# A change to a kernel

A Trainium2 kernel in Tile. Each change is traced through the code before it is run; then its result is given, and at the end why.

## The inputs

From the reference program:

~~~python
D_MODEL = 1024
BATCH = 1
SEQ = 512
DEPTH = 2
GRID_W = 64
CTX_LEN = 256
HEAD_DIM = 64
ROPE_BASE = 10000.0
EPS = 1e-6
NEG_INF = -1e30
Q_BLOCK = 128
MLA_HEADS = 8
MLA_NOPE = 64
MLA_ROPE = 32
MLA_V = 64
MLA_Q_RANK = 256
MLA_KV_RANK = 128
MLA_IN = MLA_Q_RANK + MLA_KV_RANK + MLA_ROPE
NA_HEADS = 8
NA_KR_MAX = 8
NA_KC = 16
NA_CB = 16
NA_KB = 2 * NA_KC
SWA_HEADS = 16
SWA_KV_HEADS = 2
SWA_WINDOW = 128
SWA_BLOCK = 128
D_FF = (-(-8 * D_MODEL // 3) + 255) // 256 * 256
EVEN_IN = MLA_IN + 3 * NA_HEADS * HEAD_DIM
EVEN_OUT = MLA_HEADS * MLA_V + NA_HEADS * HEAD_DIM
ODD_IN = (SWA_HEADS + 2 * SWA_KV_HEADS) * HEAD_DIM
ODD_OUT = SWA_HEADS * HEAD_DIM
N_EVEN = (DEPTH + 1) // 2
N_ODD = DEPTH // 2
kernel_name = 'hybrid_mla_natten_swa_dit'
_drawn_inputs = setup_inputs
def setup_inputs(seed: int = 0) -> dict:
    key = jax.random.key(seed)
    ks = jax.random.split(key, 20)
    nrm = jax.random.normal
    f32 = jnp.float32
    return {
        'x': nrm(ks[0], (BATCH, SEQ, D_MODEL), f32),
        'c': nrm(ks[1], (BATCH, D_MODEL), f32),
        'ctx': nrm(ks[2], (BATCH, CTX_LEN, D_MODEL), f32),
        'c_ctx': nrm(ks[3], (D_MODEL,), f32),
        'mod_w': nrm(ks[4], (DEPTH, D_MODEL, 6 * D_MODEL), f32) * (0.5 * D_MODEL ** -0.5),
        'mod_b': nrm(ks[5], (DEPTH, 6 * D_MODEL), f32) * 0.02,
        'even_w_in': nrm(ks[6], (N_EVEN, D_MODEL, EVEN_IN), f32) * D_MODEL ** -0.5,
        'mla_q_norm': 1.0 + 0.02 * nrm(ks[7], (N_EVEN, MLA_Q_RANK), f32),
        'mla_kv_norm': 1.0 + 0.02 * nrm(ks[8], (N_EVEN, MLA_KV_RANK), f32),
        'mla_w_q_up': nrm(ks[9], (N_EVEN, MLA_Q_RANK, MLA_HEADS * (MLA_NOPE + MLA_ROPE)), f32) * MLA_Q_RANK ** -0.5,
        'mla_w_uk': nrm(ks[10], (N_EVEN, MLA_HEADS, MLA_KV_RANK, MLA_NOPE), f32) * MLA_NOPE ** -0.5,
        'mla_w_uv': nrm(ks[11], (N_EVEN, MLA_HEADS, MLA_KV_RANK, MLA_V), f32) * MLA_KV_RANK ** -0.5,
        'na_rel_bias': 0.2 * nrm(ks[12], (N_EVEN, NA_HEADS, 2 * NA_KR_MAX - 1, 2 * NA_KC - 1), f32),
        'even_w_out': nrm(ks[13], (N_EVEN, EVEN_OUT, D_MODEL), f32) * EVEN_OUT ** -0.5,
        'odd_w_in': nrm(ks[14], (N_ODD, D_MODEL, ODD_IN), f32) * D_MODEL ** -0.5,
        'swa_sinks': nrm(ks[15], (N_ODD, SWA_HEADS), f32),
        'odd_w_out': nrm(ks[16], (N_ODD, ODD_OUT, D_MODEL), f32) * ODD_OUT ** -0.5,
        'ffn_w_gate_up': nrm(ks[17], (DEPTH, D_MODEL, 2 * D_FF), f32) * D_MODEL ** -0.5,
        'ffn_w_down': nrm(ks[18], (DEPTH, D_FF, D_MODEL), f32) * D_FF ** -0.5,
        'final_norm': 1.0 + 0.02 * nrm(ks[19], (D_MODEL,), f32),
    }
def setup_inputs(seed=0):
    import zlib
    import numpy as np
    out = dict(_drawn_inputs(seed))
    spreads = {}
    factors = {'mla_q_norm': 8.0,
     'mla_kv_norm': 8.0,
     'na_rel_bias': 8.0,
     'swa_sinks': 28.791,
     'final_norm': 8.108}
    for name, (base, spread) in spreads.items():
        noise = np.random.default_rng([zlib.crc32(name.encode()), seed]).standard_normal(out[name].shape)
        drawn = base * np.exp(spread * noise) if base else spread * noise
        out[name] = jnp.asarray(drawn.astype(out[name].dtype))
    for name, factor in factors.items():
        out[name] = (out[name] * factor).astype(out[name].dtype)
    return out
~~~

## The kernel

This version passes the check below.

~~~python
from contextlib import ExitStack
import numpy as np
import concourse.bass as bass
from concourse import mybir
from concourse._compat import with_exitstack
F32 = mybir.dt.float32
F32R = mybir.dt.float32r
AF = mybir.ActivationFunctionType
ALU = mybir.AluOpType
AX = mybir.AxisListType
P = 128
D = 1024
KT = D // P
NL = 512
NX = 256
NT = NL + NX
GW = 64
CB = 16
NBLK = 4
EPS = 1e-6
BIG = -1e30
NFF = 22
CHUNKS = ((0, 6), (6, 6), (12, 5), (17, 5))
MLA_SCALE = 96.0 ** -0.5
LOWEST = -3.0e38
LATS = slice(0, NL)
CTXS = slice(NL, NT)
BUFS = dict(b=26, st=12, wr=3, wh=3, wl=3, p=5, ph=4, pl=4, sm=24, nb=3)
PBUFS = dict(s=4, t=2, o=1, d=1)
HALVES = (slice(0, 256), slice(256, 512))
SWAP8 = [(i // 16) * 16 + (i % 16 + 8) % 16 for i in range(32)]
SWAP16 = [(i + 16) % 32 for i in range(32)]
def span(n):
    return max(0, n - 1), min(NBLK, n + 2)
@with_exitstack
def hybrid_kernel(ctx: ExitStack, tc, I, out):
    nc = tc.nc
    sb = ctx.enter_context(tc.tile_pool(name="sb", bufs=1))
    ps = ctx.enter_context(tc.tile_pool(name="ps", bufs=1, space=bass.MemoryType.PSUM))
    dr = ctx.enter_context(tc.tile_pool(name="dr", bufs=1, space=bass.MemoryType.DRAM))
    count = [0]
    def T(tag, shape, dt=F32):
        count[0] += 1
        return sb.tile(shape, dt, tag=tag, name=f"{tag}_{count[0]}", bufs=BUFS.get(tag, 1))
    def B(dt=F32, tag="b"):
        return T(tag, [P, NT], dt)
    def PS(tag):
        count[0] += 1
        return ps.tile([P, 512], F32, tag=tag, name=f"ps{tag}_{count[0]}", bufs=PBUFS[tag])
    ring = [0]
    def PG():
        ring[0] += 1
        return PS("stsdtsod"[ring[0] % 8])
    def dma(o, i):
        return nc.sync.dma_start(f(o), f(i))
    V, S, G, PE = nc.vector, nc.scalar, nc.gpsimd, nc.tensor
    def f(ap):
        return ap.bitcast(F32) if ap.dtype == F32R else ap
    def const(name, shape, dt=F32):
        t = T(name, shape, F32)
        dma(t, I[name])
        if dt is F32:
            return t
        r = T(name + "_r", shape, dt)
        S.copy(r, t)
        return r
    cond = T("cond", [P, 2, D])
    for v in range(2):
        G.dma_start(cond[:, v, :], I["cond"][v].partition_broadcast(P))
    X = [B() for _ in range(KT)]
    for k in range(KT):
        dma(X[k][:, LATS], I["xc"][k, :, LATS])
    modb = const("modb", [P, 96])
    eps = T("eps", [P, 1])
    V.memset(eps, EPS)
    ones = T("ones", [P, P])
    V.memset(ones, 1.0)
    zeros = T("zeros", [P, 1])
    G.memset(zeros, 0.0)
    for v in range(2):
        S.activation(cond[:, v, :], cond[:, v, :], AF.Silu)
    junk = T("junk", [P, D], mybir.dt.bfloat16)
    raw, MOD = {}, {}
    def mod_tile(l, comp, m, vecs, pool=True):
        w = T("wr", [P, D])
        dma(w, I["mod_w"][l * 48 + comp * 8 + m])
        for v in vecs:
            if m == 0:
                raw[l, comp, v] = [T(f"raw{l}{comp}{v}", [P, 8]), T(f"mod{l}{comp}{v}", [P, 8])]
            r, t = (x[:, m : m + 1] for x in raw[l, comp, v])
            if v == 0 or not pool:
                V.tensor_tensor_reduce(out=junk, in0=w, in1=cond[:, v, :], op0=ALU.mult, op1=ALU.add, scale=1.0,
                                       scalar=0.0, accum_out=r)
            else:
                G.tensor_tensor(w, w, cond[:, v, :], op=ALU.mult)
                S.activation(w, w, AF.Identity, accum_out=r)
            at = l * 48 + comp * 8 + m
            V.scalar_tensor_tensor(t, r, 1.0 if comp in (1, 4) else 0.0, modb[:, at : at + 1],
                                   op0=ALU.add, op1=ALU.add)
            MOD[l, comp, v, m] = t
    todo = [(0, comp, m, (0, 1)) for comp in (2, 4, 3, 5) for m in range(8)]
    todo += [(1, comp, m, (0, 1)) for comp in (1, 0) for m in range(8)]
    todo += [(1, comp, m, (0,)) for comp in (2, 4, 3, 5) for m in range(8)]
    def bg(n=1):
        for _ in range(min(n, len(todo))):
            mod_tile(*todo.pop(0))
    def need(l, comp):
        while any(t[0] == l and t[1] == comp for t in todo):
            bg()
    def load_w(src, kt, m):
        r = T("wr", [P, kt * m])
        dma(r, src)
        h = T("wh", [P, kt, m], F32R)
        hf = h.rearrange("p k m -> p (k m)")
        S.copy(hf, r)
        lo = T("wl", [P, kt, m], F32R)
        V.tensor_tensor(lo.rearrange("p k m -> p (k m)"), r, f(hf), op=ALU.subtract)
        return h, lo
    def mm3(outs, w, mov, first=True, last=True):
        wh, wl = w
        n = len(mov)
        for o, c in outs:
            for k, (mh, ml) in enumerate(mov):
                PE.matmul(o, wh[:, k], mh[:, c], start=first and k == 0, stop=False)
                PE.matmul(o, wh[:, k], ml[:, c], start=False, stop=False)
                PE.matmul(o, wl[:, k], mh[:, c], start=False, stop=last and k == n - 1)
    def banks(cols, get, rows=P):
        return [(get()[:rows, : c.stop - c.start], c) for c in cols]
    def PQ():
        return PS("d")
    def split(src, eng=None, dst=None):
        p, n = src.shape
        h, lo = dst or (B(F32R), B(F32R))
        S.copy(h[:p, :n], src)
        (eng or V).tensor_tensor(lo[:p, :n], src, f(h[:p, :n]), op=ALU.subtract)
        return h, lo
    def rstd(srcs, nfeat, c, r, get=PQ):
        n = c.stop - c.start
        acc = B(tag="p")
        S.activation(acc[:, :n], srcs[0][:, c], AF.Square)
        for s in srcs[1:]:
            t = B(tag="p")
            S.activation(t[:, :n], s[:, c], AF.Square)
            V.tensor_tensor(acc[:, :n], acc[:, :n], t[:, :n], op=ALU.add)
        d = get()
        PE.matmul(d[:, :n], ones, acc[:, :n], start=True, stop=True)
        S.activation(acc[:, :n], d[:, :n], AF.Sqrt, bias=eps, scale=1.0 / nfeat)
        V.reciprocal(r[:, c], acc[:, :n])
    def modulate(dst, src, k, r, l, comp, v, c):
        t = B(tag="p")
        h, lo = dst
        sc, sh = MOD[l, comp + 1, v, k], MOD[l, comp, v, k]
        V.scalar_tensor_tensor(t[:, c], src[:, c], sc, r[:, c], op0=ALU.mult, op1=ALU.mult)
        S.activation(h[:, c], t[:, c], AF.Identity, bias=sh, scale=1.0)
        V.scalar_tensor_tensor(lo[:, c], t[:, c], sh, f(h[:, c]), op0=ALU.add, op1=ALU.subtract)
    def normed(src, l, comp, streams, get):
        r = B()
        res = [(B(F32R), B(F32R)) for _ in range(KT)]
        for c, v in streams:
            rstd(src, D, c, r, get)
            for k in range(KT):
                modulate(res[k], src[k], k, r, l, comp, v, c)
        return res
    def rope(dst, src, tabs, swap):
        p = src.shape[0]
        sh = T("p", [P, NT])
        V.stream_shuffle(sh[:p, :NL], src, mask=swap)
        V.tensor_tensor(dst, src, tabs[:p, 0, :], op=ALU.mult)
        G.tensor_tensor(sh[:p, :NL], sh[:p, :NL], tabs[:p, 1, :], op=ALU.mult)
        V.tensor_tensor(dst, dst, sh[:p, :NL], op=ALU.add)
    def put_v(v, kt, src):
        c = kt * P
        S.copy(v[:, c : c + 64], src)
        V.tensor_tensor(v[:, c + 64 : c + 128], src, f(v[:, c : c + 64]), op=ALU.subtract)
    def softmax(p, c, nm, extra=None):
        dn = T("sm", [P, 3])
        S.activation(p[:, c], p[:, c], AF.Exp, bias=nm, scale=-1.0, accum_out=dn[:, 0:1])
        if extra is not None:
            S.activation(dn[:, 1:2], nm, AF.Exp, bias=extra, scale=1.0)
            V.tensor_tensor(dn[:, 0:1], dn[:, 0:1], dn[:, 1:2], op=ALU.add)
        V.reciprocal(dn[:, 2:3], dn[:, 0:1])
        G.tensor_tensor(p[:, c], p[:, c], dn[:, 2:3].to_broadcast([P, c.stop - c.start]), op=ALU.mult)
    def turned(blocks):
        n = len(blocks) * P
        o = PS("t")
        for i, b in enumerate(blocks):
            PE.transpose(o[:, i * P : (i + 1) * P], b, ident)
        h, lo = T("ph", [P, 512], F32R), T("pl", [P, 512], F32R)
        S.copy(h[:, :n], o[:, :n])
        V.tensor_tensor(lo[:, :n], o[:, :n], f(h[:, :n]), op=ALU.subtract)
        return h, lo
    def weighted(o, v, ps_qk, qtiles):
        kts = sorted({kt for _, kt in ps_qk}, key=lambda kt: (kt < 4, kt))
        qtiles = list(qtiles)
        units, cur = [], []
        for kt in kts:
            qs = [q for q in qtiles if (q, kt) in ps_qk]
            if len(cur) + len(qs) > 4:
                units.append(cur)
                cur = []
            cur += [(kt, q) for q in qs]
        units.append(cur)
        for u in units:
            h, lo = turned([ps_qk[q, kt] for kt, q in u])
            i = 0
            while i < len(u):
                kt = u[i][0]
                n = sum(1 for x in u if x[0] == kt)
                c = slice((u[i][1] - qtiles[0]) * P, (u[i][1] - qtiles[0] + n) * P)
                w = v[:, kt * P : (kt + 1) * P]
                PE.matmul(o[:, c], w, h[:, i * P : (i + n) * P], start=kt == kts[0], stop=False)
                PE.matmul(o[:, c], w, lo[:, i * P : (i + n) * P], start=False, stop=kt == kts[-1])
                i += n
    def gather_out(side, o, dst):
        n = dst.shape[1]
        t = T("pl", [P, 512])
        a, b = 64 * side, 64 - 64 * side
        S.copy(t[a : a + 64, :n], o[b : b + 64, :n])
        V.tensor_tensor(dst[a : a + 64], o[a : a + 64, :n], t[a : a + 64, :n], op=ALU.add)
    def take(p, c, s, bias, start):
        nm = T("sm", [P, 1])
        V.tensor_tensor_reduce(out=p[:, c], in0=s, in1=bias, op0=ALU.add, op1=ALU.min, scale=-1.0, scalar=start,
                               accum_out=nm)
        return nm
    def latent_half(qs, scores, v, reach, bias, sink, o):
        sc = PS("s")
        for i, n in enumerate(qs):
            scores(sc[:, i * NX : (i + 1) * NX], n, CTXS)
        blocks = {}
        for i, n in enumerate(qs):
            a, z = reach(n)
            w = (z - a) * P
            s = PS("s")[:, :w]
            scores(s, n, slice(a * P, z * P))
            p = B(tag="p")
            nm = take(p, slice(w, w + NX), sc[:, i * NX : (i + 1) * NX], zeros.to_broadcast([P, NX]),
                      -LOWEST if sink is None else sink[1])
            nm = take(p, slice(0, w), s, bias(n), nm)
            softmax(p, slice(0, w + NX), nm, sink and sink[0])
            for j, kt in enumerate([*range(a, z), 4, 5]):
                blocks[n, kt] = p[:, j * P : (j + 1) * P]
        weighted(o, v, blocks, qs)
    def context_half(scores, v, o):
        sc = PS("s")
        p = B(tag="p")
        blocks = {}
        for i in range(2):
            c = slice(i * NX, (i + 1) * NX)
            scores(sc[:, c], 4 + i, CTXS)
            softmax(p, c, take(p, c, sc[:, c], zeros.to_broadcast([P, NX]), -LOWEST))
            for j in range(2):
                blocks[i, 4 + j] = p[:, i * NX + j * P : i * NX + (j + 1) * P]
        weighted(o, v, blocks, [0, 1])
    def new_q():
        return [T("st", [P, NT], F32R) for _ in range(2)]
    def new_k():
        return [(T("st", [P, NT], F32R), T("st", [P, NT], F32R)) for _ in range(2)]
    def put_q(ts, scale):
        def use(src, c):
            for side, t in enumerate(ts):
                r, x = slice(64 * side, 64 * side + 64), slice(64 - 64 * side, 128 - 64 * side)
                S.activation(t[r, c], src[r], AF.Copy, scale=scale)
                V.scalar_tensor_tensor(t[x, c], src[r], scale, f(t[r, c]), op0=ALU.mult, op1=ALU.subtract)
        return use
    def put_k(ks):
        def use(src, c):
            for side, (k1, k2) in enumerate(ks):
                r, x = slice(64 * side, 64 * side + 64), slice(64 - 64 * side, 128 - 64 * side)
                S.copy(k1[r, c], src[r])
                S.copy(k1[x, c], src[r])
                V.tensor_tensor(k2[r, c], src[r], f(k1[r, c]), op=ALU.subtract)
                V.tensor_tensor(k2[x, c], src[r], f(k1[r, c]), op=ALU.subtract)
        return use
    def put(t, rows=P):
        def use(src, c):
            S.copy(t[:rows, c], src)
        return use
    def stacked_scores(t1, ks):
        def scores(o, q, keys):
            x = t1[:, q * P : (q + 1) * P]
            PE.matmul(o, x, ks[0][:, keys], start=True, stop=False)
            PE.matmul(o, x, ks[1][:, keys], start=False, stop=True)
        return scores
    r = B()
    rstd(X, D, LATS, r, lambda: PS("t"))
    A = [(B(F32R), B(F32R)) for _ in range(KT)]
    def load_start(k):
        w = T("wr", [P, 768])
        dma(w, I["w_start"][k])
        return split(w, dst=(T("wh", [P, 768], F32R), T("wl", [P, 768], F32R)))
    def three(o, a, b, first, last):
        PE.matmul(o, a[0], b[0], start=first, stop=False)
        PE.matmul(o, a[0], b[1], start=False, stop=False)
        PE.matmul(o, a[1], b[0], start=False, stop=last)
    def start_products(k, c, ov, oqk):
        w = load_start(k)
        wv = [x[:, :512] for x in w]
        for i, o in enumerate(ov):
            tok = slice(c.start + i * P, c.start + (i + 1) * P)
            three(o, [x[:, tok] for x in A[k]], wv, k == 0, k == KT - 1)
        for i, o in enumerate(oqk):
            three(o, [x[:, 512 + i * P : 640 + i * P] for x in w], [x[:, c] for x in A[k]], k == 0, k == KT - 1)
    ov = [PS("s"), PS("s"), PS("s"), PS("o")]
    oqk = [PS("d"), PS("t")]
    for k in range(KT):
        mod_tile(0, 1, k, (0, 1))
        mod_tile(0, 0, k, (0, 1))
        dma(X[k][:, CTXS], I["xc"][k, :, CTXS])
        modulate(A[k], X[k], k, r, 0, 0, 0, LATS)
        start_products(k, LATS, ov, oqk)
    ident = const("ident", [P, P])
    rstd(X, D, CTXS, r, lambda: PS("t"))
    for k in range(KT):
        modulate(A[k], X[k], k, r, 0, 0, 1, CTXS)
    VN = [[B(F32R) for _ in range(2)] for _ in range(4)]
    def put_vs(vs, kt, o):
        for h in range(8):
            put_v(vs[h // 2][h % 2], kt, o[:, 64 * h : 64 * h + 64])
    t1, ks = new_q(), new_k()
    put_q(t1, 0.125)(oqk[0], LATS)
    put_k(ks)(oqk[1], LATS)
    for t in range(4):
        put_vs(VN, t, ov[t])
    ov = [PS("s"), PS("s")]
    oqk = [PS("d")[:, :NX], PS("t")[:, :NX]]
    for k in range(KT):
        start_products(k, CTXS, ov, oqk)
    put_q(t1, 0.125)(oqk[0], CTXS)
    put_k(ks)(oqk[1], CTXS)
    for t in range(2):
        put_vs(VN, 4 + t, ov[t])
    def project(w, use, cols=(LATS, CTXS), rows=P):
        for c in cols:
            o = banks([c], PQ, rows)
            mm3(o, w, A)
            use(*o[0])
    def nb_tiles(h):
        ts = [T("nb", [P, 640]) for _ in range(2)]
        for i in range(2):
            dma(ts[i], I["nb"][h, i])
        cut = (slice(0, 256), slice(256, 640), slice(0, 384), slice(384, 640))
        return lambda n: ts[n // 2][:, cut[n]]
    ON = []
    for p in range(4):
        if p:
            t1, ks = new_q(), new_k()
            project(load_w(I["w_in0"][p], KT, P), put_q(t1, 0.125))
            project(load_w(I["w_in0"][4 + p], KT, P), put_k(ks))
        po = B()
        for s in range(2):
            nb = nb_tiles(2 * p + s)
            v = VN[p][s]
            scores = stacked_scores(t1[s], ks[s])
            o = PS("o")
            for half in range(2):
                latent_half((2 * half, 2 * half + 1), scores, v, span, nb, None, o[:, HALVES[half]])
            gather_out(s, o, po[:, LATS])
            o = PS("o")
            context_half(scores, v, o[:, :NX])
            gather_out(s, o, po[:, CTXS])
            bg(1)
        ON.append(po)
    lat_raw = []
    for i in range(3):
        t = B()
        project(load_w(I["w_in0"][8 + i], KT, P), put(t))
        lat_raw.append(t)
    rope0 = const("rope0", [P, 2, NL])
    kr = B()
    def put_rope(t, tabs, swap, rows=P):
        def use(src, c):
            if c is LATS:
                rope(t[:rows, c], src, tabs, swap)
            else:
                S.copy(t[:rows, c], src)
        return use
    project(load_w(I["w_kr"], KT, 32), put_rope(kr, rope0, SWAP8, 32), rows=32)
    gains = const("mla_gain", [P, 3])
    def gained(tiles, g0):
        r = B(tag="p")
        for c in (LATS, CTXS):
            rstd(tiles, P * len(tiles), c, r)
        res = []
        for i, t in enumerate(tiles):
            V.scalar_tensor_tensor(t, t, gains[:, g0 + i : g0 + i + 1], r, op0=ALU.mult, op1=ALU.mult)
            res.append(split(t))
        return res
    CKV = gained(lat_raw[2:], 2)
    CQ = gained(lat_raw[:2], 0)
    w_kv = load_w(I["w_ukv"], 2, 512)
    KR = split(kr[:32, :NT])
    VM = [[B(F32R) for _ in range(2)] for _ in range(4)]
    for t in range(6):
        o = PQ()
        tok = slice(t * P, (t + 1) * P)
        three(o, [x[:, tok] for x in CKV[0]], [x[:, 1] for x in w_kv], True, True)
        put_vs(VM, t, o)
    w_qn = load_w(I["w_qn"], 2, 512)
    w_qr = load_w(I["w_qr"], 2, 256)
    def cut(w, a, m):
        return w[0][:, :, a : a + m], w[1][:, :, a : a + m]
    def up(w, mov, use):
        for c in (LATS, CTXS):
            o = banks([c], PG)
            mm3(o, w, mov)
            use(*o[0])
    QR = []
    for i in range(2):
        t = B(tag="p")
        up(cut(w_qr, i * P, P), CQ, put_rope(t, rope0, SWAP8))
        h, lo = B(F32R), B(F32R)
        S.activation(h, t, AF.Copy, scale=MLA_SCALE)
        V.scalar_tensor_tensor(lo, t, MLA_SCALE, f(h), op0=ALU.mult, op1=ALU.subtract)
        QR.append((h, lo))
    KA = [[T("st", [P, NT], F32R) for _ in range(2)] for _ in range(2)]
    for ka, kc in KA:
        S.copy(ka[64:96], f(KR[0][:32]))
        S.copy(kc[64:96], f(KR[1][:32]))
    kn, qn = [B() for _ in range(4)], [B() for _ in range(4)]
    for p in range(4):
        up(cut((w_kv[0][:, 0:1], w_kv[1][:, 0:1]), p * P, P), CKV, put(kn[p]))
        up(cut(w_qn, p * P, P), CQ, put(qn[p]))
    OM = []
    for p in range(4):
        qs = []
        for s in range(2):
            h = 2 * p + s
            r = slice(64 * s, 64 * s + 64)
            rr = slice(32 * (h % 4), 32 * (h % 4) + 32)
            ka, kc = KA[s]
            S.copy(ka[:64], kn[p][r])
            V.tensor_tensor(kc[:64], kn[p][r], f(ka[:64]), op=ALU.subtract)
            qa, qb = T("st", [P, NT], F32R), T("st", [P, NT], F32R)
            S.activation(qa[:64], qn[p][r], AF.Copy, scale=MLA_SCALE)
            V.scalar_tensor_tensor(qb[:64], qn[p][r], MLA_SCALE, f(qa[:64]), op0=ALU.mult, op1=ALU.subtract)
            G.dma_start(qa[64:96], QR[h // 4][0][rr])
            G.dma_start(qb[64:96], QR[h // 4][1][rr])
            qs.append((qa, qb))
        po = B()
        for s in range(2):
            ka, kc = KA[s]
            qa, qb = qs[s]
            def scores(o, q, keys):
                q = slice(q * P, (q + 1) * P)
                PE.matmul(o, qa[:96, q], ka[:96, keys], start=True, stop=False)
                PE.matmul(o, qb[:96, q], ka[:96, keys], start=False, stop=False)
                PE.matmul(o, qa[:96, q], kc[:96, keys], start=False, stop=True)
            v = VM[p][s]
            o = PS("o")
            for half in range(2):
                latent_half((2 * half, 2 * half + 1), scores, v, lambda n: (0, 4), lambda n: zeros.to_broadcast([P, NL]), None, o[:, HALVES[half]])
            gather_out(s, o, po[:, LATS])
            o = PS("o")
            context_half(scores, v, o[:, :NX])
            gather_out(s, o, po[:, CTXS])
        OM.append(po)
    need(0, 2)
    H = []
    for k in range(KT):
        t = B()
        dma(t, I["xc"][k])
        H.append(t)
    O = [split(o, dst=(B(F32R, "st"), B(F32R))) for o in ON + OM]
    def add_residual(m, o, l, comp, v, c, dst=None):
        g = MOD[l, comp, v, m]
        if dst is None or v:
            V.scalar_tensor_tensor((dst or H[m])[:, c], o, g, H[m][:, c], op0=ALU.mult, op1=ALU.add)
            return
        d = dst[:, c].rearrange("p (r n c) -> p n r c", n=4, r=8)
        for n in range(NBLK):
            b = slice(n * P, (n + 1) * P)
            V.scalar_tensor_tensor(d[:, n], o[:, b].rearrange("p (r c) -> p r c", r=8), g,
                                   H[m][:, b].rearrange("p (r c) -> p r c", r=8), op0=ALU.mult, op1=ALU.add)
    def output(src, mov, l, comp, streams, dst=None):
        for c, v in streams:
            for m in range(KT):
                w = load_w(src(m), len(mov), P)
                o = banks([c], PG)
                mm3(o, w, mov)
                add_residual(m, o[0][0], l, comp, v, c, dst and dst[m])
                bg(1)
    STREAMS0 = ((LATS, 0), (CTXS, 1))
    STREAMS1 = ((HALVES[0], 0), (HALVES[1], 0))
    output(lambda m: I["w_out0"][m], O, 0, 2, STREAMS0)
    def ffn(l, streams):
        need(l, 3)
        need(l, 4)
        a = normed(H, l, 3, streams, PG)
        wide = [c for c, _ in streams] if l == 0 else [LATS]
        for ci, (k0, kc) in enumerate(CHUNKS):
            hs = []
            for j in range(k0, k0 + kc):
                cols = [c for c, _ in streams] if j < 2 else wide
                s = B(tag="p")
                dst = [B(F32R, "st") for i in range(2)]
                og = banks(cols, PG)
                mm3(og, load_w(I["w_gu"][l, j, 0], KT, P), a)
                for o, c in og:
                    S.activation(s[:, c], o, AF.Silu)
                ou = banks(cols, PG)
                mm3(ou, load_w(I["w_gu"][l, j, 1], KT, P), a)
                for o, c in ou:
                    V.tensor_tensor(s[:, c], s[:, c], o, op=ALU.mult)
                    S.copy(dst[0][:, c], s[:, c])
                    V.tensor_tensor(dst[1][:, c], s[:, c], f(dst[0][:, c]), op=ALU.subtract)
                hs.append(dst)
                bg(1)
            need(l, 5)
            src = lambda m: I["w_dn"][l, m, :, k0 * P : (k0 + kc) * P]
            if ci < len(CHUNKS) - 1:
                for m in range(KT):
                    o = banks(wide, PG)
                    mm3(o, load_w(src(m), kc, P), hs)
                    for i, (x, c) in enumerate(o):
                        add_residual(m, x, l, 5, i, c)
            else:
                new = [B() for _ in range(KT)] if l == 0 else None
                output(src, hs, l, 5, streams, new)
        return new
    H = ffn(0, STREAMS0)
    need(1, 0)
    need(1, 1)
    A = normed(H, 1, 0, STREAMS0, PG)
    parked = []
    for k in range(KT):
        t = dr.tile([P, NL], F32, name=f"parked{k}")
        dma(t, H[k][:, LATS])
        parked.append(t)
    rope1 = T("rope0", [P, 2, NL])
    dma(rope1, I["rope1"])
    mask = const("swa_mask", [P, 384])
    sink_bc = const("sink_bc", [P, 16])
    sink_neg = T("sink_neg", [P, 16])
    V.tensor_scalar(sink_neg, sink_bc, -1.0, None, op0=ALU.mult)
    k32, v32, KS = B(), B(), new_k()
    project(load_w(I["w_in1"][8], KT, P), put_rope(k32, rope1, SWAP16))
    put_k(KS)(k32, slice(0, NT))
    project(load_w(I["w_in1"][9], KT, P), put(v32))
    VS = [B(F32R), B(F32R)]
    for t in range(6):
        o = PS("t")
        PE.transpose(o[:, :P], v32[:, t * P : (t + 1) * P], ident)
        for s in range(2):
            put_v(VS[s], t, o[:, 64 * s : 64 * s + 64])
    def swa_bias(n):
        a, z = span(n)
        return mask[:, (a - n + 1) * P : (z - n + 1) * P]
    OS = []
    for p in range(8):
        kv = p // 4
        q, t1 = B(tag="p"), new_q()
        project(load_w(I["w_in1"][p], KT, P), put_rope(q, rope1, SWAP16), (LATS,))
        put_q(t1, 0.125)(q[:, LATS], LATS)
        po = B()
        for s in range(2):
            h = 2 * p + s
            scores = stacked_scores(t1[s], KS[kv])
            o = PS("o")
            for half in range(2):
                latent_half((2 * half, 2 * half + 1), scores, VS[kv], span, swa_bias,
                           (sink_bc[:, h : h + 1], sink_neg[:, h : h + 1]), o[:, HALVES[half]])
            gather_out(s, o, po[:, LATS])
        OS.append(po)
        bg(1)
    need(1, 2)
    H = []
    for k in range(KT):
        t = B()
        dma(t[:, LATS], parked[k])
        H.append(t)
    O = [split(o[:, LATS], dst=(B(F32R, "st"), B(F32R))) for o in OS]
    output(lambda m: I["w_out1"][m], O, 1, 2, STREAMS1)
    ffn(1, STREAMS1)
    fn = const("final_norm", [P, 8])
    r = B()
    for c in HALVES:
        rstd(H, D, c, r, PG)
        for m in range(KT):
            o = B(tag="p")
            V.scalar_tensor_tensor(o[:, c], H[m][:, c], fn[:, m : m + 1], r[:, c], op0=ALU.mult, op1=ALU.mult)
            dma(out[m, :, c], o[:, c])
def _panels(w, m=P):
    k, n = w.shape
    return np.ascontiguousarray(w.reshape(k // P, P, n // m, m).transpose(2, 1, 0, 3)).reshape(n // m, P, -1)
def _rope_table(pos, half, rep):
    inv = (np.float32(10000.0) ** (-np.arange(0, half, 2, dtype=np.float32) / np.float32(half))).astype(np.float32)
    rows = []
    for x in pos:
        ang = inv[:, None] * x.astype(np.float32)[None, :]
        c, s = np.cos(ang), np.sin(ang)
        rows.append(np.stack([np.concatenate([c, c]), np.concatenate([-s, s])], axis=1))
    return np.ascontiguousarray(np.tile(np.concatenate(rows), (rep, 1, 1)).astype(np.float32))
def _arrange(a):
    t = np.arange(NL)
    n, rr, cc = t // 128, (t // CB) % 8, t % CB
    perm = rr * GW + n * CB + cc
    r = {}
    xc = np.concatenate([a["x"][0][perm], a["ctx"][0]], axis=0)
    r["xc"] = xc.T.reshape(KT, P, NT)
    r["cond"] = np.concatenate([a["c"], a["c_ctx"][None]], axis=0)
    r["mod_w"] = a["mod_w"].transpose(0, 2, 1).reshape(96, P, D)
    r["modb"] = a["mod_b"].reshape(96, P).T
    w = a["even_w_in"][0]
    mla, na = w[:, :416], w[:, 416:]
    r["w_in0"] = _panels(np.concatenate([na[:, :1024], mla[:, :384]], axis=1))
    r["w_kr"] = _panels(mla[:, 384:], 32)[0]
    r["w_start"] = np.concatenate([na[:, 1024:], na[:, :128], na[:, 512:640]], axis=1).reshape(KT, P, 768)
    qu = a["mla_w_q_up"][0].reshape(256, 8, 96)
    r["w_qn"] = _panels(qu[:, :, :64].reshape(256, 512), 512)[0]
    r["w_qr"] = _panels(qu[:, :, 64:].reshape(256, 256), 256)[0]
    uk = a["mla_w_uk"][0].transpose(1, 0, 2).reshape(P, 512)
    uv = a["mla_w_uv"][0].transpose(1, 0, 2).reshape(P, 512)
    r["w_ukv"] = np.concatenate([uk, uv], axis=1)
    r["mla_gain"] = np.concatenate([a["mla_q_norm"][0].reshape(2, P), a["mla_kv_norm"]], axis=0).T
    r["rope0"] = _rope_table((perm // GW, perm % GW), 16, 4)
    r["rope1"] = _rope_table((t // GW, t % GW), 32, 2)
    bias = np.pad(a["na_rel_bias"][0], ((0, 0), (0, 0), (0, 1)), constant_values=BIG)
    u = np.arange(P)
    ur, uc = u // CB, u % CB
    tiles = []
    for qb in range(NBLK):
        for kb in range(*span(qb)):
            qc, kc = qb * CB + uc[:, None], kb * CB + uc[None, :]
            start = np.clip(qc - 8, 0, GW - 16)
            ok = (kc >= start) & (kc < start + 16)
            tiles.append(bias[:, ur[None, :] - ur[:, None] + 7, np.where(ok, kc - qc + 15, 31)])
    r["nb"] = np.concatenate(tiles, axis=2).reshape(8, P, 2, 640).transpose(0, 2, 1, 3)
    r["w_out0"] = _panels(np.concatenate([a["even_w_out"][0][512:], a["even_w_out"][0][:512]], axis=0))
    gu = a["ffn_w_gate_up"].reshape(2, KT, P, 2, NFF, P)
    r["w_gu"] = gu.transpose(0, 4, 3, 2, 1, 5).reshape(2, NFF, 2, P, 1024)
    dn = a["ffn_w_down"].reshape(2, NFF, P, KT, P)
    r["w_dn"] = dn.transpose(0, 3, 2, 1, 4).reshape(2, KT, P, NFF * P)
    r["w_in1"] = _panels(a["odd_w_in"][0])
    r["w_out1"] = _panels(a["odd_w_out"][0])
    s = a["swa_sinks"][0]
    r["sink_bc"] = np.tile(s[None], (P, 1))
    d = u[:, None] - u[None, :]
    prev, nxt = np.where(d <= 0, 0, BIG), np.where(d >= 0, 0, BIG)
    r["swa_mask"] = np.concatenate([prev, 0 * d, nxt], axis=1)
    r["final_norm"] = a["final_norm"].reshape(8, P).T
    r["ident"] = np.eye(P)
    return {k: np.ascontiguousarray(x, dtype=np.float32) for k, x in r.items()}
_INS = ['x', 'c', 'ctx', 'c_ctx', 'mod_w', 'mod_b', 'even_w_in', 'mla_q_norm', 'mla_kv_norm', 'mla_w_q_up',
        'mla_w_uk', 'mla_w_uv', 'na_rel_bias', 'even_w_out', 'odd_w_in', 'swa_sinks', 'odd_w_out',
        'ffn_w_gate_up', 'ffn_w_down', 'final_norm']
_OUTS = [((1, 512, 1024), 'float32')]
def kernel(**inputs):
    import numpy as _np
    import concourse.bacc as _bacc
    import concourse.tile as _tile
    from concourse import mybir as _mybir
    from concourse.bass_utils import run_bass_kernel_spmd as _run
    nc = _bacc.Bacc("TRN2", target_bir_lowering=False, num_devices=1)
    arrays, args = {}, {}
    for name, a in _arrange({n: _np.asarray(inputs[n]) for n in _INS}).items():
        arrays[f"in_{name}_dram"] = a
        args[name] = nc.dram_tensor(f"in_{name}_dram", a.shape, _mybir.dt.from_np(a.dtype), kind="ExternalInput").ap()
    out = nc.dram_tensor("out_0_dram", (KT, P, NL), F32, kind="ExternalOutput").ap()
    with _tile.TileContext(nc) as tc:
        hybrid_kernel(tc, args, out)
    r = _run(nc, [arrays], core_ids=[0])
    got = r.results[0]["out_0_dram"].reshape(D, NL)
    return _np.ascontiguousarray(got.T)[None]
~~~

## The check

Each version is built for the chip and then run in the instruction-level simulator with its race detector on. The run must end, and the outputs must be finite and agree with the reference within bounds. A version can fail by a data race, a semaphore race, a deadlock, NaN or inf, wrong values, a read of memory that it has not written, or a refusal by the build. The simulator fills memory that was never written with NaN and refuses most reads of bytes that still belong to an earlier tile. Tile gives a tile its slot at its first write; tiles of one tag take their slots in the order in which the code first writes them, while other ready work may be reordered; a deadlock over slots is found when the kernel is built.

## Change 1, to the kernel above

~~~diff
--- before.py
+++ after.py
@@ -25,8 +25,8 @@
 LOWEST = -3.0e38
 LATS = slice(0, NL)
 CTXS = slice(NL, NT)
-BUFS = dict(b=26, st=12, wr=3, wh=3, wl=3, p=5, ph=4, pl=4, sm=24, nb=3)
-PBUFS = dict(s=4, t=2, o=1, d=1)
+BUFS = dict(b=26, st=12, wr=3, wh=3, wl=3, p=5, ph=4, pl=4, sm=12, nb=3)
+PBUFS = dict(s=3, t=2, o=1, d=2)
 HALVES = (slice(0, 256), slice(256, 512))
 SWAP8 = [(i // 16) * 16 + (i % 16 + 8) % 16 for i in range(32)]
 SWAP16 = [(i + 16) % 32 for i in range(32)]
@@ -57,7 +57,7 @@
     def f(ap):
         return ap.bitcast(F32) if ap.dtype == F32R else ap
     def const(name, shape, dt=F32):
-        t = T(name, shape, F32)
+        t = T(name if dt is F32 else "nb", shape, F32)
         dma(t, I[name])
         if dt is F32:
             return t
@@ -172,14 +172,22 @@
         c = kt * P
         S.copy(v[:, c : c + 64], src)
         V.tensor_tensor(v[:, c + 64 : c + 128], src, f(v[:, c : c + 64]), op=ALU.subtract)
-    def softmax(p, c, nm, extra=None):
-        dn = T("sm", [P, 3])
-        S.activation(p[:, c], p[:, c], AF.Exp, bias=nm, scale=-1.0, accum_out=dn[:, 0:1])
-        if extra is not None:
-            S.activation(dn[:, 1:2], nm, AF.Exp, bias=extra, scale=1.0)
-            V.tensor_tensor(dn[:, 0:1], dn[:, 0:1], dn[:, 1:2], op=ALU.add)
-        V.reciprocal(dn[:, 2:3], dn[:, 0:1])
-        G.tensor_tensor(p[:, c], p[:, c], dn[:, 2:3].to_broadcast([P, c.stop - c.start]), op=ALU.mult)
+    def finish_pair(po, dn, nq):
+        rc, hl = T("sm", [P, 6, 2]), T("sm", [P, 6, 4], F32R)
+        h, lo = (hl.rearrange("p q (s x) -> p q s x", x=2)[:, :nq, :, x] for x in range(2))
+        V.reciprocal(rc[:, :nq], dn[:, :nq])
+        V.tensor_copy(h, rc[:, :nq])
+        V.tensor_tensor(lo, rc[:, :nq], f(h), op=ALU.subtract)
+        rows = B(F32R, "p")
+        for q0, n in ((0, 4), (4, 2))[: 1 if nq == 4 else 2]:
+            c = slice(q0 * P, (q0 + n) * P)
+            d = PS("t")
+            for i in range(n):
+                PE.matmul(d[:4, i * P : (i + 1) * P], hl[:, q0 + i, :], ident_r, start=True, stop=True)
+            S.copy(rows[:4, c], d[:4, : n * P])
+            d = PS("t")
+            PE.matmul(d[:, : n * P], sel, rows[:4, c], start=True, stop=True)
+            V.tensor_tensor(po[:, c], po[:, c], d[:, : n * P], op=ALU.mult)
     def turned(blocks):
         n = len(blocks) * P
         o = PS("t")
@@ -217,12 +225,12 @@
         a, b = 64 * side, 64 - 64 * side
         S.copy(t[a : a + 64, :n], o[b : b + 64, :n])
         V.tensor_tensor(dst[a : a + 64], o[a : a + 64, :n], t[a : a + 64, :n], op=ALU.add)
-    def take(p, c, s, bias, start):
-        nm = T("sm", [P, 1])
+    def exps(p, c, nm, dn):
+        S.activation(p[:, c], p[:, c], AF.Exp, bias=nm, scale=-1.0, accum_out=dn)
+    def take(p, c, s, bias, start, nm):
         V.tensor_tensor_reduce(out=p[:, c], in0=s, in1=bias, op0=ALU.add, op1=ALU.min, scale=-1.0, scalar=start,
                                accum_out=nm)
-        return nm
-    def latent_half(qs, scores, v, reach, bias, sink, o):
+    def latent_half(qs, scores, v, reach, bias, start, dn, mx, o):
         sc = PS("s")
         for i, n in enumerate(qs):
             scores(sc[:, i * NX : (i + 1) * NX], n, CTXS)
@@ -233,24 +241,37 @@
             s = PS("s")[:, :w]
             scores(s, n, slice(a * P, z * P))
             p = B(tag="p")
-            nm = take(p, slice(w, w + NX), sc[:, i * NX : (i + 1) * NX], zeros.to_broadcast([P, NX]),
-                      -LOWEST if sink is None else sink[1])
-            nm = take(p, slice(0, w), s, bias(n), nm)
-            softmax(p, slice(0, w + NX), nm, sink and sink[0])
+            take(p, slice(w, w + NX), sc[:, i * NX : (i + 1) * NX], zeros.to_broadcast([P, NX]), start, mx(n))
+            take(p, slice(0, w), s, bias(n), mx(n), mx(n))
+            exps(p, slice(0, w + NX), mx(n), dn(n))
             for j, kt in enumerate([*range(a, z), 4, 5]):
                 blocks[n, kt] = p[:, j * P : (j + 1) * P]
         weighted(o, v, blocks, qs)
-    def context_half(scores, v, o):
+    def context_half(scores, v, dn, mx, o):
         sc = PS("s")
         p = B(tag="p")
         blocks = {}
         for i in range(2):
             c = slice(i * NX, (i + 1) * NX)
             scores(sc[:, c], 4 + i, CTXS)
-            softmax(p, c, take(p, c, sc[:, c], zeros.to_broadcast([P, NX]), -LOWEST))
+            take(p, c, sc[:, c], zeros.to_broadcast([P, NX]), -LOWEST, mx(4 + i))
+            exps(p, c, mx(4 + i), dn(4 + i))
             for j in range(2):
                 blocks[i, 4 + j] = p[:, i * NX + j * P : i * NX + (j + 1) * P]
         weighted(o, v, blocks, [0, 1])
+    def head(side, scores, v, reach, bias, start, sums, mins, po, ctx_q):
+        def dn(q):
+            return sums[:, q, side : side + 1]
+        def mx(q):
+            return mins[:, q, side : side + 1]
+        o = PS("o")
+        for half in range(2):
+            latent_half((2 * half, 2 * half + 1), scores, v, reach, bias, start, dn, mx, o[:, HALVES[half]])
+        gather_out(side, o, po[:, LATS])
+        if ctx_q:
+            o = PS("o")
+            context_half(scores, v, dn, mx, o[:, :NX])
+            gather_out(side, o, po[:, CTXS])
     def new_q():
         return [T("st", [P, NT], F32R) for _ in range(2)]
     def new_k():
@@ -309,6 +330,9 @@
         modulate(A[k], X[k], k, r, 0, 0, 0, LATS)
         start_products(k, LATS, ov, oqk)
     ident = const("ident", [P, P])
+    sel = const("sel", [4, P], F32R)
+    ident_r = T("ident_r", [P, P], F32R)
+    S.copy(ident_r, ident)
     rstd(X, D, CTXS, r, lambda: PS("t"))
     for k in range(KT):
         modulate(A[k], X[k], k, r, 0, 0, 1, CTXS)
@@ -347,18 +371,11 @@
             project(load_w(I["w_in0"][p], KT, P), put_q(t1, 0.125))
             project(load_w(I["w_in0"][4 + p], KT, P), put_k(ks))
         po = B()
+        sums, mins = T("sm", [P, 6, 2]), T("sm", [P, 6, 2])
         for s in range(2):
-            nb = nb_tiles(2 * p + s)
-            v = VN[p][s]
-            scores = stacked_scores(t1[s], ks[s])
-            o = PS("o")
-            for half in range(2):
-                latent_half((2 * half, 2 * half + 1), scores, v, span, nb, None, o[:, HALVES[half]])
-            gather_out(s, o, po[:, LATS])
-            o = PS("o")
-            context_half(scores, v, o[:, :NX])
-            gather_out(s, o, po[:, CTXS])
+            head(s, stacked_scores(t1[s], ks[s]), VN[p][s], span, nb_tiles(2 * p + s), -LOWEST, sums, mins, po, True)
             bg(1)
+        finish_pair(po, sums, 6)
         ON.append(po)
     lat_raw = []
     for i in range(3):
@@ -437,6 +454,7 @@
             G.dma_start(qb[64:96], QR[h // 4][1][rr])
             qs.append((qa, qb))
         po = B()
+        sums, mins = T("sm", [P, 6, 2]), T("sm", [P, 6, 2])
         for s in range(2):
             ka, kc = KA[s]
             qa, qb = qs[s]
@@ -445,14 +463,9 @@
                 PE.matmul(o, qa[:96, q], ka[:96, keys], start=True, stop=False)
                 PE.matmul(o, qb[:96, q], ka[:96, keys], start=False, stop=False)
                 PE.matmul(o, qa[:96, q], kc[:96, keys], start=False, stop=True)
-            v = VM[p][s]
-            o = PS("o")
-            for half in range(2):
-                latent_half((2 * half, 2 * half + 1), scores, v, lambda n: (0, 4), lambda n: zeros.to_broadcast([P, NL]), None, o[:, HALVES[half]])
-            gather_out(s, o, po[:, LATS])
-            o = PS("o")
-            context_half(scores, v, o[:, :NX])
-            gather_out(s, o, po[:, CTXS])
+            head(s, scores, VM[p][s], lambda n: (0, 4), lambda n: zeros.to_broadcast([P, NL]), -LOWEST, sums, mins, po,
+                 True)
+        finish_pair(po, sums, 6)
         OM.append(po)
     need(0, 2)
     H = []
@@ -528,7 +541,8 @@
         parked.append(t)
     rope1 = T("rope0", [P, 2, NL])
     dma(rope1, I["rope1"])
-    mask = const("swa_mask", [P, 384])
+    mask = T("nb", [P, 384])
+    dma(mask, I["swa_mask"])
     sink_bc = const("sink_bc", [P, 16])
     sink_neg = T("sink_neg", [P, 16])
     V.tensor_scalar(sink_neg, sink_bc, -1.0, None, op0=ALU.mult)
@@ -552,14 +566,13 @@
         project(load_w(I["w_in1"][p], KT, P), put_rope(q, rope1, SWAP16), (LATS,))
         put_q(t1, 0.125)(q[:, LATS], LATS)
         po = B()
+        sums, mins, extra = T("sm", [P, 6, 2]), T("sm", [P, 6, 2]), T("sm", [P, 4, 2])
         for s in range(2):
             h = 2 * p + s
-            scores = stacked_scores(t1[s], KS[kv])
-            o = PS("o")
-            for half in range(2):
-                latent_half((2 * half, 2 * half + 1), scores, VS[kv], span, swa_bias,
-                           (sink_bc[:, h : h + 1], sink_neg[:, h : h + 1]), o[:, HALVES[half]])
-            gather_out(s, o, po[:, LATS])
+            head(s, stacked_scores(t1[s], KS[kv]), VS[kv], span, swa_bias, sink_neg[:, h : h + 1], sums, mins, po, False)
+            S.activation(extra[:, :, s], mins[:, :4, s], AF.Exp, bias=sink_bc[:, h : h + 1], scale=1.0)
+        V.tensor_tensor(sums[:, :4], sums[:, :4], extra, op=ALU.add)
+        finish_pair(po, sums, 4)
         OS.append(po)
         bg(1)
     need(1, 2)
@@ -639,6 +652,7 @@
     r["swa_mask"] = np.concatenate([prev, 0 * d, nxt], axis=1)
     r["final_norm"] = a["final_norm"].reshape(8, P).T
     r["ident"] = np.eye(P)
+    r["sel"] = (np.arange(4)[:, None] // 2 == u[None, :] // 64).astype(np.float32)
     return {k: np.ascontiguousarray(x, dtype=np.float32) for k, x in r.items()}
 _INS = ['x', 'c', 'ctx', 'c_ctx', 'mod_w', 'mod_b', 'even_w_in', 'mla_q_norm', 'mla_kv_norm', 'mla_w_q_up',
         'mla_w_uk', 'mla_w_uv', 'na_rel_bias', 'even_w_out', 'odd_w_in', 'swa_sinks', 'odd_w_out',
~~~

### Trace

1. The hunks, in order.
 - `BUFS`/`PBUFS`: tag `sm` goes 24→12, PSUM `s` 4→3, `d` 1→2.
 - `const`: the F32 staging tile of an F32R constant moves to tag `nb`.
 - `softmax` is replaced by `finish_pair`: two `sm` tiles, one `p` tile, two `t` banks per chunk.
 - `take`, `exps`, `latent_half`, `context_half`, `head`: statistics go to columns of `sums` and `mins`.
 - New constants `sel` and `ident_r`.
 - The NA, MLA and SWA loops allocate `sums`, `mins` (SWA also `extra`) and call `finish_pair`.
 - `mask` moves to tag `nb`; `_arrange` adds `r["sel"]`.

2. PSUM slots. 3+2+1+2 = 8 banks, the bank count the Trainium skill's PSUM page gives. Does any place hold four `s` tiles? The opening takes `[PS("s"), PS("s"), PS("s"), PS("o")]`, three. `latent_half` takes `sc`, then one `s` per query tile: exactly three, and `sc` and each `s` are last read by `take`, before `weighted`. The ring `"stsdtsod"` hands out at most two live tiles (`og`, then `ou` after the Silu reads). During the opening, `oqk[1]` holds one `t`, and `rstd(X, D, CTXS, r, lambda: PS("t"))` uses the other. No wait points forward.

3. SBUF bytes per partition, since the kernel is nearly full. b 26·3072 = 79872; st 36864; wr, wh, wl 3·12288 = 36864; p 15360; ph and pl 16384; sm 12·96 = 1152; nb 7680; cond 8192; modb 384; ones 512; junk 2048; raw and MOD 40·32 = 1280; ident, ident_r, sel_r 1536; rope0 4096; sink_bc and sink_neg 128; final_norm 32; eps, zeros, mla_gain 96 with each padded to 32. Total: 212480. The limit is about 208 KiB (about 212,800), leaving about 300. Against the old layout: swa_mask leaves (−1536), sel_r and ident_r add 1024, and sm goes from 24·32 = 768 to 1152. That is 128 fewer bytes with padding. It fits.

4. Tag `nb`, 3 slots. `sel` staging is the first writer; its only reader is `S.copy(r, t)`, after which it is free. Each `nb_tiles` takes two; the last pair ends in layer 0. `mask` then takes a slot and stays until the last SWA head, and nothing later asks for `nb`: `sel` is the only F32R `const`. The [4,128] tile is smaller than the 2560-byte slot. Closed.

5. Tag `sm`, 12 slots. A SWA pair uses sums, mins, extra, rc, hl: five. Each one's last reader is within its own pair, before the next pair's tiles in code order. Two pairs overlap in ten slots; no cycle.

6. Statistics, NA pair, side 0, n = 0. The first `take` over the context columns has `start` −LOWEST and writes `mins[:, 0, 0:1]`. The second has `scalar=mx(n)` and `accum_out=mx(n)`. Does the overlap spoil the minimum? The scalar is the reduction's starting value and the accumulator comes out as a result; the Trainium skill's DVE page describes an accumulator output as a main instruction followed by an accumulator read, so the write follows the load. The RAW from the first `take` is a tracked tile dependency. Result −max over 512 scores. `exps` then writes `sums[:, 0, 0]`, and its bias reads that minimum. The middle tile n = 2 and the context ones 4, 5 go to their own columns; side 1 uses the other column. All 12 cells of both tiles are written for nq = 6.

7. SWA: `ctx_q` is False, so only q = 0..3 are written. `extra[:, :, s]` reads `mins[:, :4, s]`, [P,4] with step 2, after `head` has written those four. The sum adds [P,4,2] to [P,4,2], both sides written. `finish_pair(po, sums, 4)` reads `dn[:, :4]` and takes only chunk `(0, 4)`. Cells 4 and 5 of sums, rc and hl stay unwritten; does any line read them? `hl[:, q0 + i, :]` has q0+i ≤ 3, so no. The minimum starts from `sink_neg`, so with a dominating sink extra is 1, and otherwise sums is at least 1: the reciprocal is finite.

8. `finish_pair`, nq = 6. `hl` is [P,6,4], viewed as s,x: h at columns 0 and 2, lo at 1 and 3. `V.tensor_copy(h, rc...)` and the subtraction write F32R, the form in which other matmul operands here are produced; `f(h)` bitcasts between equal sizes, so strides hold. The first matmul has K = 128, M = 4, N = 128 and gives d[j, i·128+u] = hl[u, q0+i, j]. Four `start=True` writes share one bank: does each clear an earlier one? The skill's PSUM page states that the flag clears bits, not data, and nothing accumulates afterwards. `S.copy` reads only `d[:4, : n * P]`, all written: 512 columns, then 256.

9. Broadcast. `sel[j,u] = (j//2 == u//64)`, so row u receives h+lo of side u//64. `gather_out` put side 0 in rows 0–63 and side 1 in 64–127 of `po`. Columns q·128 of `po` match c: 0–511 latent, 512–767 context. Both operands start at partition 0 with K = 4 and N ≤ 512, one bank. The final multiply has one PSUM input and an SBUF output on VectorE, legal. `rows[:4, c]` is written by the copy just before. The GpSimd normalisation that vanished touched SBUF only.

10. Does deferring the normalisation change values? Weights stay in [0,1] after subtracting the maximum, the value product is linear, and hi and lo parts are added before the multiply. The factor carries a split pair, so precision is kept. `ON`, `OM` and `OS` are split only after `finish_pair`.

11. Names: `I["sel"]` exists through `_arrange`, shape (4,128) float32; `ident` is loaded before `S.copy(ident_r, ident)`; `ident_r` and `sel` are set before the first `finish_pair`. `p` tiles: rows is one more of five, after the pair's weights are consumed.

12. Weighing. No race, gap or cycle turned up. The riskiest new access is the M = 4 transpose of `hl` in F32R, closed by the lines that write h and lo over `:nq` and by the loop bound 4 or 2. The narrow SBUF margin is closed by the byte sum. The forecast is a pass.

Verdict before the run: it passes the check (chance of passing: 85 in 100).

### Result

The version passed the check.

## Why change 1 passed

A near version deadlocked:

~~~text
DeadlockException: Deadlock detected!
Tile nb_225_1020 (needed by I-1022, InstDMACopy from kernel.py::55) is waiting for a slot of tag 'nb' of pool 'sb' (bufs=3); all of that tag's slots are held by nb_164_839, nb_165_840, nb_224_1019.
Tile pss_43_139 (needed by I-182, InstMatmult from kernel.py::292) is waiting for a slot of tag 's' of pool 'ps' (bufs=2); all of that tag's slots are held by pss_41_137, pss_42_138.
Tile rope0_1969_10215 (needed by I-10216, InstDMACopy from kernel.py::55) is waiting for a slot of tag 'rope0' of pool 'sb' (bufs=1); all of that tag's slots are held by rope0_685_2857.
[cut]
~~~

From that version to this one (the hunks that bear on the fault; 12 others are left out):

~~~diff
--- before.py
+++ after.py
@@ -26,6 +26,6 @@
 LATS = slice(0, NL)
 CTXS = slice(NL, NT)
-BUFS = dict(b=26, st=12, wr=3, wh=3, wl=3, p=5, ph=4, pl=4, sm=24, nb=3)
-PBUFS = dict(s=2, t=2, o=2, d=2)
+BUFS = dict(b=26, st=12, wr=3, wh=3, wl=3, p=5, ph=4, pl=4, sm=12, nb=3)
+PBUFS = dict(s=3, t=2, o=1, d=2)
 HALVES = (slice(0, 256), slice(256, 512))
 SWAP8 = [(i // 16) * 16 + (i % 16 + 8) % 16 for i in range(32)]
~~~

The tightest place is the opening. `ov = [PS("s"), PS("s"), PS("s"), PS("o")]` opens three `s` accumulators, and `start_products` adds to all of them on every `k`. They are read only after the loop over `KT`, by `put_vs(VN, t, ov[t])`, so with three `wh` and three `wl` slots for the eight values of `k` all three must hold slots together. `PBUFS = dict(s=3, t=2, o=1, d=2)` gives exactly three, within the eight PSUM banks that the Trainium skill's PSUM page states. `latent_half` also takes three, `sc` and one `s` per query tile, but two slots would do there: `take` reads the first query tile's `s` before the code writes the second's.

The near version had `s=2, t=2, o=2, d=2`, also eight banks but split wrongly. The message shows it: `pss_43_139`, needed by matmul I-182, waits for a slot of tag `s` with `bufs=2`, held by `pss_41_137` and `pss_42_138`. Those two are released only after the products of every `k`, but each `k` takes a `wh` and a `wl` tile (three slots each) that the third tile's waiting products also read, so the weights for `k` = 3 get no slot and neither tile is ever finished. The waits on `nb` and `rope0` are likely downstream of that stop.

The deciding rule comes from the code and the message: tiles of one tag that are accumulated together need a slot each when the waiting tile's products hold operand slots that the other tiles' later products need. The kernel before the change was protected by `s=4`. The build finds this deadlock, so no program reaches a chip.

The trace in hindsight. The forecast was right. Step 2 decided it: it counts `[PS("s"), PS("s"), PS("s"), PS("o")]` as three `s` tiles against three slots, and `latent_half` as three again. The first of these counts is the one that the near version, with two slots, fails. Recounting gives the same figures: 3+2+1+2 = 8 banks; 212480 bytes against about 212,800, leaving about 300; 12 cells of `sums` and of `mins` written for `nq` = 6; 512 columns, then 256, in `finish_pair`. The three `s` tiles of `latent_half` in step 2 are a count of tiles taken, not of slots needed at once. The pass settles the doubts over the space margin, the `scalar` and `accum_out` overlap and the F32R matmul with four columns for the build and the simulator; a chip run is not run.

To carry over. When a change redistributes PSUM slots between tags, count for each tag the accumulators that are open together across a loop and read only after it, and check that the tag has that many slots, not merely that the banks sum to eight.
